# A change to a kernel

A Trainium2 kernel in raw Bass. Each change is traced through the code before it is run; then its result is given, and at the end why.

## The inputs

From the reference program:

~~~python
D_MODEL = 1024
BATCH = 1
SEQ = 1024
DEPTH = 2
DEC_BATCH = 1
DEC_SEQ = 64
PAST_LEN = 1024
CHUNK = 64
D_MIX = D_MODEL
A_WIDTH = D_MIX // 2
A_BLOCKS = 8
A_BLOCK_W = A_WIDTH // A_BLOCKS
CONV_W = 4
LRU_C = 8.0
B_HEAD_DIM = 64
B_WIDTH = D_MIX // 4
B_HEADS = B_WIDTH // B_HEAD_DIM
IDX_HEADS = 8
IDX_DIM = 32
TOPK_MAX = 256
C_HALF = 32
C_HEAD_DIM = 2 * C_HALF
C_WIDTH = D_MIX // 4
C_HEADS = C_WIDTH // C_HEAD_DIM
Q_BLOCK = 128
EPS = 1e-6
IN_SIZES = (A_WIDTH, A_WIDTH, B_WIDTH, B_WIDTH, B_WIDTH, B_WIDTH, IDX_HEADS * IDX_DIM, IDX_DIM, IDX_HEADS,
            C_WIDTH, C_WIDTH, C_WIDTH, C_WIDTH)
D_IN = sum(IN_SIZES)
kernel_name = 'hybrid_rglru_dsa_diffattn_stream_step'
~~~

The reference program's inputs, by name, type and shape:

~~~text
x_prompt: float32 [1, 1024, 1024]
x_sample: float32 [1, 64, 1024]
cache_a_conv: float32 [2, 1, 3, 512]
state_a_h: float32 [2, 1, 512]
cache_b_k: float32 [2, 1, 1024, 4, 64]
cache_b_v: float32 [2, 1, 1024, 4, 64]
cache_b_kidx: float32 [2, 1, 1024, 32]
cache_c_k: float32 [2, 1, 1024, 4, 64]
cache_c_v: float32 [2, 1, 1024, 4, 64]
norm_pre: float32 [2, 1024]
norm_post: float32 [2, 1024]
w_in: float32 [2, 1024, 3368]
w_out: float32 [2, 1024, 1024]
a_conv_w: float32 [2, 4, 512]
a_conv_b: float32 [2, 512]
a_rg_w: float32 [2, 8, 64, 64]
a_rg_b: float32 [2, 512]
a_in_w: float32 [2, 8, 64, 64]
a_in_b: float32 [2, 512]
a_lambda: float32 [2, 512]
c_lam_q1: float32 [2, 32]
c_lam_k1: float32 [2, 32]
c_lam_q2: float32 [2, 32]
c_lam_k2: float32 [2, 32]
c_subln: float32 [2, 64]
~~~

## The kernel

This version passes the check below. Parts that the changes do not touch are left out, as marked.

~~~python
import concourse.bass as bass
from concourse import mybir
from contextlib import ExitStack
DEPTH = 2
P = 128
DM = 1024
KT = DM // P
NPR, NSA = 1024, 64
N = NPR + NSA
NT = 9
SAMPLE = NT - 1
PAST = 1024
AW = 512
AJ = AW // P
TAPS = 4
AXW = (TAPS - 1) + NPR + (TAPS - 1) + NSA
ACW = AXW - (TAPS - 1)
AS0 = NPR + TAPS - 1
HB, DB = 4, 64
HC, DC = 4, 64
CHALF = 32
HI, DI = 8, 32
TOPK = 256
EPS = 1e-6
LRU_C = 8.0
BW = 256
UW = 256
BANK = 512
LOWEST = -3.4028234663852886e38
MASKED = -1e30
UNITS = ["iq", "ik", "ax0", "ax1", "ag0", "ag1", "ck", "cq", "bk", "bq", "bv", "bg", "cv", "cg"]
RING = 2
C_CONVW, C_CONVB, C_RB, C_IB, C_LAM, C_BUF, C_H0 = 0, 16, 20, 24, 28, 32, 44
C_GPRE, C_INIT, C_LAMV, C_SUB = 48, 56, 58, 58 + 4 * CHALF
C_N = C_SUB + DC
def rows(t):
    return P if t < SAMPLE else NSA
def width(t):
    return P * (t + 1) if t < SAMPLE else PAST + NSA
def pieces(w):
    return [(c, min(BANK, w - c)) for c in range(0, w, BANK)]
def even_pieces(w):
    n = -(-w // BANK)
    assert w % (2 * n) == 0 or w == PAST + NSA
    return [(c, BANK * i, min(-(-w // n) + -(-w // n) % 2, w - c)) for i, c in
            enumerate(range(0, w, -(-w // n) + -(-w // n) % 2))]
SCORED = [t for t in range(NT) if width(t) > TOPK]
SC0, _at = {}, 0
for _t in SCORED:
    SC0[_t] = _at
    _at += width(_t)
SCW = _at
IXW = SCW // 2 + N
ORDER = [0, 1, 2, SAMPLE, 3, 4, 5, 6, 7]
BITS = 31
SPLITS = [8, 8, BITS - 16]
def schedule():
    units = [(t, kind, h) for t in ORDER for kind in "CB" for h in range(4)]
    steps = []
    per = 8
    waiting = []
    def qk(i):
        return [("qk", i, m) for m in range(2 if units[i][1] == "C" else 1)]
    steps += qk(0)
    for i, (t, kind, h) in enumerate(units):
        nk = -(-width(t) // P)
        groups = [("tr", i, g) for g in range(-(-nk // 4))]
        nxt = qk(i + 1) if i + 1 < len(units) else []
        if nxt:
            steps.append(nxt.pop(0))
        if i:
            steps.append(("pv", i - 1))
        while groups or nxt:
            if groups:
                steps.append(groups.pop(0))
            if nxt:
                steps.append(nxt.pop(0))
        if i % per == 1 and i >= per:
            steps.append(("ytr", i // per - 1))
            waiting.append(i // per - 1)
        if i > per * (ORDER.index(SAMPLE) + 1) + 2 and i % per in (3, 5, 7) and waiting:
            steps.append(("proj", waiting.pop(0)))
    steps.append(("pv", len(units) - 1))
    steps.append(("ytr", NT - 1))
    for n in waiting + [NT - 1]:
        steps.append(("proj", n))
    return units, steps
ATT, STEPS = schedule()
SLOTJOBS = [("xt", t) for t in range(NT)] + [("fm", "iq", 0), ("fm", "iq", 1), ("fm", "ik", 0), ("iwt",), ("iw",)]
for _t in SCORED:
    SLOTJOBS += [("iqs", _t, 0), ("iqs", _t, 1)] if _t == SCORED[0] else []
    for _h in range(HI):
        SLOTJOBS.append(("ix", _t, _h))
        if _h in (3, 5) and _t != SCORED[-1]:
            SLOTJOBS.append(("iqs", SCORED[SCORED.index(_t) + 1], _h // 4))
SLOTJOBS += [("fm", u, s) for u in UNITS[2:6] for s in range(2)]
SLOTJOBS += [("ga", j, g) for j in range(AJ) for g in range(2)]
SLOTJOBS += [("fm", u, s) for u in UNITS[6:10] for s in range(2)]
TMG = [(0, 4), (4, 8), (8, 9)]
SLOTJOBS += [("tm", u, g) for u in UNITS[10:] for g in range(len(TMG))]
SLOTJOBS += [s for s in STEPS if s[0] in ("qk", "proj")]
SLOT = {k: n for n, k in enumerate(SLOTJOBS)}
UNIT_END = {u: ("fm", u, 1) for u in UNITS[:10]} | {u: ("tm", u, 2) for u in UNITS[10:]} | {"ik": ("iwt",)}
MAPS = [s for s in STEPS if s[0] == "qk"]
TJOB = {k: n for n, k in enumerate([s for s in STEPS if s[0] in ("tr", "ytr")])}
def groups_of(i):
    return -(-(-(-width(ATT[i][0]) // P)) // 4)
def build(nc, x0, w_in, acst, gate_w, npost, w_out, ckT, kidxT, vcache,
          y, o_k, o_ik, o_v, o_conv, o_h):
    f32, bf16, i32, u16 = mybir.dt.float32, mybir.dt.bfloat16, mybir.dt.int32, mybir.dt.uint16
    ALU = mybir.AluOpType
    ACT = mybir.ActivationFunctionType
    X = mybir.AxisListType.X
    ctx = ExitStack()
    with ctx:
        f32r = mybir.dt.float32r
        room = [nc.sbuf_base]
        def region(name, cols):
            at = (room[0] + 31) // 32 * 32
            room[0] = at + 4 * cols
            return nc.alloc_sbuf_tensor_at(name, [P, cols], f32, offset=at), at
        def rounded(name, cols, at):
            return nc.alloc_sbuf_tensor_at(name, [P, cols], f32r, offset=at)
        def sb(name, cols, dt=f32):
            at = (room[0] + 31) // 32 * 32
            room[0] = at + cols * (2 if dt == bf16 else 4)
            return nc.alloc_sbuf_tensor_at(name, [P, cols], dt, offset=at)
# ... lines 128 to 135 left out
        r_res, at_res = region("r_res", DM)
        gpost = sb("gpost", DM)
# ... lines 138 to 151 left out
        wo = r_xn[:, 0:KT * DM].rearrange("p (k n) -> p k n", k=KT)
        qk = r_qk[:, :].rearrange("p (c n) -> p c n", c=8)
# ... lines 154 to 164 left out
        yTb = r_ax[:, 0:4 * N].rearrange("p (c n) -> p c n", c=4)
        ag = r_ag[:, :].rearrange("p (j n) -> p j n", j=AJ)
# ... lines 167 to 176 left out
        qpb = r_sc[:, 4 * N:4 * N + 4 * P].rearrange("p (h c n) -> p h c n", h=2, c=2)
        ixh = r_ix[:, :].bitcast(bf16)
        unsel = {t: ixh[:, SC0[t]:SC0[t] + width(t)] for t in SCORED}
        eqs = ixh[:, SCW:SCW + N]
        eqn = r_ix[:, :].bitcast(u16)[:, SCW + N:SCW + 2 * N]
        sc = {t: r_sc[:, SC0[t]:SC0[t] + width(t)] for t in SCORED}
        ex = [r_sc[:, b * N:(b + 1) * N] for b in range(4)]
        ring = [r_w[:, b * KT * UW:(b + 1) * KT * UW].rearrange("p (k n) -> p k n", k=KT) for b in range(RING)]
        pT = [r_w[:, b * NT * P:(b + 1) * NT * P].rearrange("p (k n) -> p k n", k=NT) for b in range(2)]
        yt = [r_w[:, 2 * NT * P + b * 512:2 * NT * P + (b + 1) * 512] for b in range(2)]
        ysq = r_w[:, 2 * NT * P + 1024:2 * NT * P + 1024 + DC]
        mixsq = r_w[:, :].bitcast(bf16)[:, 2 * (2 * NT * P + 1024 + DC):2 * (2 * NT * P + 1024 + DC) + DM]
        wg = r_res[:, :].rearrange("p (j g n) -> p j g n", j=AJ, g=2)
        res = r_res
        ssx, rsx = sm[:, 0:NT], sm[:, 16:16 + NT]
        iw = sm[:, 32:32 + NT * HI].rearrange("p (t h) -> p t h", t=NT)
        cnt, need = sm[:, 104:111], sm[:, 112:119]
        bitf = sm[:, 120:121]
        sp4, nsp8 = sm[:, 124:128], sm[:, 220:224]
        spt = sm[:, 128:144].rearrange("p (a j) -> p a j", a=4)
        lams = sm[:, 144:148]
        nlam = sm[:, 148:149]
        negm = sm[:, 152:156]
        den = sm[:, 156:160]
        rden = sm[:, 160:164]
        mixc = sm[:, 164:166]
        msc, rsc = sm[:, 168:172], sm[:, 172:176]
        sso, rso = sm[:, 176:178], sm[:, 178:180]
        hl = sm[:, 184:192].rearrange("p (j g) -> p j g", j=AJ)
        cvl = sm[:, 192:216].rearrange("p (j g c) -> p j g c", j=AJ, g=2)
        lamp = sm[:, 216:217]
        v, smask, cb, kb = smi[:, 0:7], smi[:, 7:14], smi[:, 14:21], smi[:, 21:28]
        bitv = smi[:, 28:29]
        lamjunk = sb("lamjunk", CHALF)
        sub2 = sb("sub2", DC)
        ps = ctx.enter_context(nc.psum_tensor("ps", [P, 8 * BANK], f32))
        slot_ap = [ps[:, 0:3 * BANK], ps[:, 3 * BANK:6 * BANK]]
        tbank = ps[:, 6 * BANK:7 * BANK]
        obank = ps[:, 7 * BANK:7 * BANK + DC]
        SEMS = []
        def sem(name):
            s = ctx.enter_context(nc.semaphore(name))
            SEMS.append(s)
            return s
        filled = [sem("filled_a"), sem("filled_b")]
        drained = [sem("drained_a"), sem("drained_b")]
        t_filled, t_drained = sem("t_filled"), sem("t_drained")
        o_filled, o_drained = sem("o_filled"), sem("o_drained")
        x_in = [sem("x_in0"), sem("x_in1")]
        cst_in, wg_zero, wg_in = sem("cst_in"), sem("wg_zero"), sem("wg_in")
        w_ready = [sem("w_ready0"), sem("w_ready1")]
        ikc_in = sem("ikc_in")
        ss_ready, rs_ready, xs_ready = sem("ss_ready"), sem("rs_ready"), sem("xs_ready")
        rl_used = sem("rl_used")
        pads = sem("pads")
        conv_done, cvl_done = sem("conv_done"), sem("cvl_done")
        sp_e, sp_ready = sem("sp_e"), sem("sp_ready")
        dve_step, pool_step = sem("dve_step"), sem("pool_step")
        tanh_ready, ez_ready, ez1_ready = sem("tanh_ready"), sem("ez_ready"), sem("ez1_ready")
        ikf_ready, high_ready, kc_high, kc_low = sem("ikf_ready"), sem("high_ready"), sem("kc_high"), sem("kc_low")
        qc_ready, qb_ready, qp_zero = sem("qc_ready"), sem("qb_ready"), sem("qp_zero")
# ... lines 238 to 250 left out
        setup = ctx.enter_context(nc.semaphore("setup"))
        copied = [ctx.enter_context(nc.semaphore("copied%d" % t)) for t in range(NT)]
        with nc.Block() as block:
            @block.sync
            def _(sp):
                for t in range(NT):
                    sp.dma_start(y[P * t:P * t + rows(t), :], x0[P * t:P * t + rows(t), :]).then_inc(copied[t], 16)
            @block.vector
            def _(dve):
                dve.wait_ge(setup, 4)
                idr = r_xn[:, 0:P]
                nc.vector.tensor_copy(idr, ident[:, :]).then_inc(setup, 1)
                dve.wait_ge(setup, 5)
                fold = r_xn[:, P:P + DI]
                nc.vector.tensor_tensor(fold, idr[:, 0:DI], idr[:, DI:2 * DI], ALU.add).then_inc(setup, 1)
                dve.wait_ge(setup, 6)
                nc.vector.tensor_tensor(fold, fold, idr[:, 2 * DI:3 * DI], ALU.add).then_inc(setup, 1)
                dve.wait_ge(setup, 7)
                nc.vector.tensor_tensor(fold, fold, idr[:, 3 * DI:4 * DI], ALU.add).then_inc(setup, 1)
                dve.wait_ge(setup, 8)
                for n, m in enumerate((selh, sell)):
                    nc.vector.memset(m[:, :].bitcast(f32), 0.0).then_inc(setup, 1)
                    dve.wait_ge(setup, 9 + 3 * n)
                    for g in (n, n + 2):
                        nc.vector.tensor_copy(m[:, DI * g:DI * (g + 1)], fold).then_inc(setup, 1)
            @block.gpsimd
            def _(pool):
                nc.gpsimd.memset(ident[:, :], 0.0).then_inc(setup, 1)
                nc.gpsimd.memset(diagm[:, :], 0.0).then_inc(setup, 1)
                nc.gpsimd.memset(mhalf[:, :], -0.5)
                nc.gpsimd.memset(chunk[:, :], 0.0).then_inc(setup, 1)
                pool.wait_ge(setup, 3)
                nc.gpsimd.memset(chunk[0:64, 64:128], 1.0)
                nc.gpsimd.affine_select(out=ident[:, :], in_=ident[:, :], compare_op=ALU.not_equal, fill=1.0,
                                        base=0, pattern=[[-1, P]], channel_multiplier=1).then_inc(setup, 1)
                nc.gpsimd.affine_select(out=diagm[:, :], in_=diagm[:, :], compare_op=ALU.not_equal, fill=MASKED,
                                        base=0, pattern=[[-1, P]], channel_multiplier=1)
        def on_slot(key, w=3 * BANK, r=P):
            return slot_ap[SLOT[key] % 2][0:r, 0:w]
        def wait_filled(eng, key):
            n = SLOT[key]
            eng.wait_ge(filled[n % 2], n // 2 + 1)
        def wait_drained(eng, key):
            n = SLOT[key]
            eng.wait_ge(drained[n % 2], n // 2 + 1)
        def drains(ins, key):
            return ins.then_inc(drained[SLOT[key] % 2], 1)
        def tokens_ready(eng):
            wait_drained(eng, ("tm", UNITS[-1], 1))
            wait_drained(eng, ("tm", UNITS[-1], 2))
        def sample_v(kt, kind, h):
            col = {"B": 0, "C": 2}[kind] * BW + DB * h
            if kt < PAST // P:
                return vc[:, kt, (0 if kind == "B" else BW) + DB * h:(0 if kind == "B" else BW) + DB * (h + 1)], P
            return vg[0:NSA, SAMPLE, col:col + DB], NSA
        def evac_pT(eng, copy, i, g):
            t = ATT[i][0]
            r, w = rows(t), width(t)
            eng.wait_ge(t_filled, TJOB[("tr", i, g)] + 1)
            if i >= 2 and g == 0:
                eng.wait_ge(o_filled, i - 1)
# ... lines 312 to 316 left out
            if w % P and k1 < 4 * g + 4 and k1 == w // P:
                ins = copy(pT[i % 2][0:w % P, k1, 0:r], src[0:w % P, k1 - k0, 0:r])
            ins.then_inc(t_drained, 1)
        def combine(dve, link, i, f):
            t, kind, h = ATT[i]
# ... lines 322 to 324 left out
            for m in range(maps):
                wait_drained(dve, ("qk", i, m))
            d = [den[0:r, (f + m) % 4:(f + m) % 4 + 1] for m in range(2)]
            rr = [rden[0:r, 2 * (i % 2) + m:2 * (i % 2) + m + 1] for m in range(2)]
# ... lines 329 to 337 left out
        def divide(dve, i, link):
            t, kind, h = ATT[i]
            n, r = i // 8, rows(t)
            vec = nc.vector
            dve.wait_ge(o_filled, i + 1)
            if n >= 2 and kind == "C" and h == 0:
                dve.wait_ge(t_filled, TJOB[("ytr", n - 2)] + 1)
            if kind == "C" and h == 0 and n >= 1:
                dve.wait_ge(y_ready, 2 * n - 1)
            col = (BW if kind == "C" else 0) + DC * h
            yy = yt[n % 2][0:r, col:col + DC]
            vec.tensor_scalar(yy, obank[0:r, :], rden[0:r, 2 * (i % 2):2 * (i % 2) + 1], None,
                              ALU.mult).then_inc(o_drained, 1)
            dve.wait_ge(o_drained, i + 1)
            if kind == "C":
                vec.scalar_tensor_tensor(ysq[0:r, :], yy, 1.0 / DC, yy, ALU.mult, ALU.mult,
                                         accum_out=msc[0:r, h:h + 1]).then_inc(yh_ready, 1)
        with nc.Fori(0, DEPTH) as layer:
            with nc.Block() as block:
                @block.sync
                def _(sp):
                    def load_x(t):
                        r0 = P * t
                        if t >= 2:
                            sp.wait_ge(xs_ready, t - 1)
                        sp.wait_ge(copied[t], 16)
                        sp.dma_start(xt[t % 2][0:rows(t), :], y[r0:r0 + rows(t), :]).then_inc(x_in[t % 2], 16)
                    def load_unit(u):
                        if u >= RING:
                            wait_filled(sp, UNIT_END[UNITS[u - RING]])
                        sp.dma_start(ring[u % RING], w_in[layer, u]).then_inc(w_ready[u % RING], 16)
# ... lines 369 to 378 left out
                    for half in range(2):
                        hp = slice(64 * half, 64 * half + 64)
                        sp.dma_start(wg[hp, :, :, 64 * half:64 * half + 64], gate_w[layer, half])\
                          .then_inc(wg_in, 16)
                    sp.dma_start(gpost[:, :], npost[layer]).then_inc(gpost_in, 16)
                    load_unit(2)
                    sp.wait_ge(ikf_ready, 1)
# ... lines 386 to 405 left out
                    def finish(n):
                        t = ORDER[n]
                        r, r0 = rows(t), P * t
                        if n >= 1:
                            sp.wait_ge(res_ready, n)
                        sp.dma_start(xres[0:r, :], y[r0:r0 + r, :]).then_inc(xres_in, 16)
                    def store(n):
                        t = ORDER[n]
                        r, r0 = rows(t), P * t
                        sp.wait_ge(res_ready, n + 1)
                        sp.dma_start(y[r0:r0 + r, :], res[0:r, :]).then_inc(y_stored, 16)
# ... lines 417 to 427 left out
                def _(pool):
                    steps = [0]
                    def link(ins):
                        steps[0] += 1
                        ins.then_inc(pool_step, 1)
                        pool.wait_ge(pool_step, steps[0])
                    nc.gpsimd.memset(r_res[:, :], 0.0).then_inc(wg_zero, 1)
                    for t in range(NT):
                        r = rows(t)
                        pool.wait_ge(ss_ready, t + 1)
                        link(nc.gpsimd.tensor_scalar(rsx[0:r, t:t + 1], ssx[0:r, t:t + 1], 1.0 / DM, EPS,
                                                     ALU.mult, ALU.add))
                        nc.gpsimd.tensor_tensor(rsx[0:r, t:t + 1], rsx[0:r, t:t + 1], mhalf[0:r, 0:1],
                                                ALU.pow).then_inc(rs_ready, 1)
                    pool.wait_ge(cst_in, 16)
                    link(nc.gpsimd.tensor_scalar(sub2[:, :], cst[:, C_SUB:C_SUB + DC],
                                                 cst[:, C_INIT + 1:C_INIT + 2], None, ALU.mult))
                    wait_drained(pool, ("fm", "ax1", 0))
                    wait_drained(pool, ("fm", "ax1", 1))
                    for j in range(AJ):
                        nc.gpsimd.tensor_copy(cvl[:, j, 0, :], ax[j][:, NPR:NPR + 3])
                        ins = nc.gpsimd.tensor_copy(cvl[:, j, 1, :], ax[j][:, AXW - 3:AXW])
                    ins.then_inc(cvl_done, 1)
                    for j in range(AJ):
                        wait_drained(pool, ("ga", j, 1))
                        nc.gpsimd.tensor_tensor(ac[j], ac[j], tw[2 * (j % 2) + 1], ALU.mult).then_inc(gx_done, 1)
                        q = ax[j][:, 0:ACW]
                        pool.wait_ge(tanh_ready, j + 1)
                        nc.gpsimd.tensor_scalar(q, q, 1.0, None, ALU.add).then_inc(ez1_ready, 1)
                        pool.wait_ge(ez1_ready, j + 1)
                        nc.gpsimd.tensor_tensor(q, q, tw[2 * (j % 2)], ALU.mult).then_inc(decay_done, 1)
                    pool.wait_ge(gx_done, AJ)
                    pool.wait_ge(root_ready, 1)
                    for j in range(AJ):
                        nc.gpsimd.tensor_tensor(ac[j], ac[j], tw[j], ALU.mult).then_inc(u_ready, 1)
                    for j in range(AJ):
                        pool.wait_ge(h_ready, 2 * j + 2)
                        if j == 0:
                            wait_drained(pool, ("fm", "ag1", 0))
                            wait_drained(pool, ("fm", "ag1", 1))
                        nc.gpsimd.tensor_tensor(ag[:, j, 0:NPR], ag[:, j, 0:NPR], tw[j][:, 0:NPR], ALU.mult)
                        nc.gpsimd.tensor_tensor(ag[:, j, NPR:N], ag[:, j, NPR:N], tw[j][:, AS0:ACW],
                                                ALU.mult).then_inc(ya_ready, 1)
                    pool.wait_ge(sel_ready, len(SCORED))
                    nc.gpsimd.memset(qpc, 0.0)
                    nc.gpsimd.memset(qpb, 0.0).then_inc(qp_zero, 1)
                    pool.wait_ge(qp_zero, 1)
                    for key in (("fm", "cq", 0), ("fm", "cq", 1), ("fm", "bq", 0), ("fm", "bq", 1)):
                        wait_drained(pool, key)
                    def pad_c(n):
                        t, r = ORDER[n], rows(ORDER[n])
                        if n:
                            wait_filled(pool, ("qk", 8 * n - 5, 1))
                        for g in range(4):
                            rg = slice(CHALF * g, CHALF * (g + 1))
                            ins = nc.gpsimd.tensor_copy(qpc[rg, g // 2, g % 2, :, 0:r],
                                                        qk[rg, QK0["cq"]:QK0["cq"] + 2, P * t:P * t + r])
                            if g < 3:
                                link(ins)
                        ins.then_inc(qc_ready, 1)
                        pool.wait_ge(qc_ready, n + 1)
                    def pad_b(n):
                        t, r = ORDER[n], rows(ORDER[n])
                        if n:
                            wait_filled(pool, ("qk", 8 * n - 1, 0))
                        for g in range(2):
                            rg = slice(DB * g, DB * (g + 1))
                            ins = nc.gpsimd.tensor_copy(qpb[rg, g, :, 0:r],
                                                        qk[rg, QK0["bq"]:QK0["bq"] + 2, P * t:P * t + r])
                            if g < 1:
                                link(ins)
                        ins.then_inc(qb_ready, 1)
                        pool.wait_ge(qb_ready, n + 1)
                    pad_c(0)
                    pad_b(0)
                    for s in STEPS:
# ... lines 504 to 508 left out
                        if s[0] == "pv":
# ... lines 510 to 513 left out
                            yy = yt[n % 2]
                            pool.wait_ge(o_drained, s[1] + 1)
                            if kind == "C":
                                pool.wait_ge(yh_ready, HC * (n + 1))
                                link(nc.gpsimd.tensor_scalar(rsc[0:r, :], msc[0:r, :], EPS, None, ALU.add))
                                link(nc.gpsimd.tensor_tensor(rsc[0:r, :], rsc[0:r, :], mhalf[0:r, :], ALU.pow))
                                c3 = yy[0:r, BW:2 * BW].rearrange("p (h d) -> p h d", h=HC)
                                g3 = vg[0:r, t, 3 * BW:4 * BW].rearrange("p (h d) -> p h d", h=HC)
                                if n == 0:
                                    tokens_ready(pool)
                                link(nc.gpsimd.tensor_tensor(
                                    c3, c3, rsc[0:r, :].unsqueeze(2).to_broadcast([r, HC, DC]), ALU.mult))
                                link(nc.gpsimd.tensor_tensor(
                                    c3, c3, sub2[0:r, :].unsqueeze(1).to_broadcast([r, HC, DC]), ALU.mult))
                                nc.gpsimd.tensor_tensor(c3, c3, g3, ALU.mult).then_inc(y_ready, 1)
                            else:
                                nc.gpsimd.tensor_tensor(yy[0:r, 0:BW], yy[0:r, 0:BW], vg[0:r, t, BW:2 * BW],
                                                        ALU.mult).then_inc(y_ready, 1)
                        elif s[0] == "proj":
                            n = s[1]
                            t = ORDER[n]
                            r = rows(t)
                            b = n % 2
                            pool.wait_ge(sso_ready, n + 1)
                            link(nc.gpsimd.tensor_scalar(rso[0:r, b:b + 1], sso[0:r, b:b + 1], 1.0 / DM, EPS,
                                                         ALU.mult, ALU.add))
                            nc.gpsimd.tensor_tensor(rso[0:r, b:b + 1], rso[0:r, b:b + 1], mhalf[0:r, 0:1],
                                                    ALU.pow).then_inc(rso_ready, 1)
                            wait_drained(pool, s)
                            pool.wait_ge(xres_in, 16 * (n + 1))
                            nc.gpsimd.tensor_tensor(res[0:r, :], res[0:r, :], xres[0:r, :], ALU.add)\
                              .then_inc(res_ready, 1)
                @block.scalar
                def _(act):
                    for t in range(NT):
                        r = rows(t)
                        act.wait_ge(x_in[t % 2], 16 * (t // 2 + 1))
                        if t:
                            act.wait_ge(ss_ready, t)
                        nc.scalar.activation(xsq[0:r, :], xt[t % 2][0:r, :], ACT.Square,
                                             accum_out=ssx[0:r, t:t + 1]).then_inc(ss_ready, 1)
# ... lines 555 to 594 left out
                    def stack_out(t, half):
                        key = ("iqs", t, half)
                        r = rows(t)
                        wait_filled(act, key)
                        if t in SCORED[2:] and half == 0:
                            wait_filled(act, ("ix", SCORED[SCORED.index(t) - 2], HI - 1))
                        src = on_slot(key).rearrange("p (g n) -> p g n", g=3)[:, 0:2, 0:2 * r]\
                            .rearrange("p g (c n) -> p g c n", c=2)
                        drains(nc.scalar.activation(iqs4[SCORED.index(t) % 2][:, 2 * half:2 * half + 2, :, 0:r], src,
                                                    ACT.Copy), key)
# ... lines 605 to 632 left out
                    for j in range(AJ):
                        b = 2 * (j % 2)
                        for g, dst in enumerate((tw[b], tw[b + 1])):
                            key = ("ga", j, g)
                            if j >= 2:
                                act.wait_ge(decay_done if g == 0 else gx_done, j - 1)
                            wait_filled(act, key)
                            bias = cst[:, (C_RB, C_IB)[g] + j:(C_RB, C_IB)[g] + j + 1]
# ... lines 641 to 658 left out
                    for u in UNITS[10:]:
                        for g, (t0, t1) in enumerate(TMG):
# ... lines 661 to 669 left out
                            drains(nc.scalar.activation(vg[0:r, t0:t1, c:c + BW], src, fn), key)
                    act.wait_ge(sel_ready, len(SCORED))
                    nmap = 0
                    for s in STEPS:
                        if s[0] == "qk":
# ... lines 675 to 679 left out
                            if i >= 2:
                                last = TJOB[("tr", i - 2, groups_of(i - 2) - 1)]
                                act.wait_ge(t_filled, last + 1)
                            ins = nc.scalar.activation(ex[2 * (i % 2) + m][0:r, 0:w], on_slot(s, w, r), ACT.Exp,
                                                       bias=negm[0:r, c:c + 1], accum_out=den[0:r, c:c + 1])
                            drains(ins, s)
                            nmap += 1
                        elif s[0] == "tr" and ATT[s[1]][1] == "C":
                            i, g = s[1], s[2]
                            evac_pT(act, nc.scalar.copy, i, g)
                        elif s[0] == "ytr":
                            n = s[1]
                            t = ORDER[n]
                            r = rows(t)
                            act.wait_ge(t_filled, TJOB[s] + 1)
                            src = tbank.rearrange("p (c n) -> p c n", c=4)[:, :, 0:r]
                            nc.scalar.activation(yTb[:, :, P * t:P * t + r], src, ACT.Copy).then_inc(t_drained, 1)
                        elif s[0] == "proj":
                            n = s[1]
                            r = rows(ORDER[n])
                            wait_filled(act, s)
                            if n >= 1:
                                act.wait_ge(sso_ready, n)
                            if n >= 2:
                                act.wait_ge(rso_ready, n - 1)
                            nc.scalar.activation(mixsq[0:r, :], on_slot(s, DM, r), ACT.Square,
                                                 accum_out=sso[0:r, n % 2:n % 2 + 1]).then_inc(sso_ready, 1)
                @block.vector
                def _(dve):
                    steps = [0]
                    def link(ins):
                        steps[0] += 1
                        ins.then_inc(dve_step, 1)
                        dve.wait_ge(dve_step, steps[0])
                    vec = nc.vector
                    dve.wait_ge(cst_in, 16)
                    for q in range(2):
                        a = cst[:, C_LAMV + 2 * q * CHALF:C_LAMV + (2 * q + 1) * CHALF]
# ... lines 718 to 723 left out
                    def scale_x(t):
                        r = rows(t)
                        dve.wait_ge(rs_ready, t + 1)
                        if t >= 2:
                            n = SLOT[("xt", t - 2)]
                            dve.wait_ge(filled[n % 2], n // 2 + 1)
                        vec.tensor_scalar(xs[t % 2][0:r, :], xt[t % 2][0:r, :], rsx[0:r, t:t + 1], None,
                                          ALU.mult).then_inc(xs_ready, 1)
# ... lines 732 to 797 left out
                    def count(bound, last_inc):
                        for c, t in enumerate(SCORED):
                            b = bound if isinstance(bound, float) else bound[0:rows(t), c:c + 1]
                            ins = vec.tensor_scalar(unsel[t][0:rows(t), :], sc[t][0:rows(t), :], b, None,
                                                    ALU.is_ge, ALU.add, accum_out=cnt[0:rows(t), c:c + 1])
                        return ins
# ... lines 804 to 810 left out
                    def search(rounds):
                        base = steps[0]
                        per = 4
                        with dve.Fori(0, rounds) as i:
                            vec.scalar_tensor_tensor(cb, v, bitv, smask, ALU.bitwise_or, ALU.bitwise_xor)\
                               .then_inc(dve_step, 1)
                            dve.wait_ge(dve_step, i * per + (base + 1))
                            count(cb.bitcast(f32), None).then_inc(dve_step, 1)
                            dve.wait_ge(dve_step, i * per + (base + 2))
                            vec.tensor_scalar(kb, cnt, float(TOPK), bitf, ALU.is_ge, ALU.mult).then_inc(dve_step, 1)
                            dve.wait_ge(dve_step, i * per + (base + 3))
                            vec.tensor_tensor(v, v, kb, ALU.bitwise_or)
                            vec.tensor_scalar(bitv, bitf, 0.5, None, ALU.mult)
                            vec.tensor_scalar(bitf, bitf, 0.5, None, ALU.mult).then_inc(dve_step, 1)
                            dve.wait_ge(dve_step, i * per + (base + 4))
                        steps[0] = base + per * rounds
                    search(SPLITS[0])
# ... lines 828 to 883 left out
                    for s in STEPS:
# ... lines 885 to 895 left out
                               .then_inc(negm_ready, 1)
                            nmap += 1
                        elif s[0] == "tr":
                            i, g = s[1], s[2]
                            if g == 0 and i == len(ATT) - 1:
                                combine(dve, link, i, first[i])
                            if ATT[i][1] == "B":
                                evac_pT(dve, vec.tensor_copy, i, g)
                            if g == 0 and i >= 1:
                                divide(dve, i - 1, link)
                        elif s[0] == "pv" and s[1] == len(ATT) - 1:
                            divide(dve, s[1], link)
                        elif s[0] == "proj":
                            n = s[1]
                            r = rows(ORDER[n])
                            dve.wait_ge(rso_ready, n + 1)
                            if n == 0:
                                dve.wait_ge(gpost_in, 16)
                            else:
                                dve.wait_ge(y_stored, 16 * n)
                            drains(vec.scalar_tensor_tensor(res[0:r, :], on_slot(s, DM, r), rso[0:r, n % 2:n % 2 + 1],
                                                            gpost[0:r, :], ALU.mult, ALU.mult), s)
                @block.tensor
                def _(pe):
                    def wait_free(key):
                        n = SLOT[key]
                        if n >= 2:
                            pe.wait_ge(drained[n % 2], n // 2)
                    def fills(ins, key):
                        ins.then_inc(filled[SLOT[key] % 2], 1)
                    for t in range(NT):
                        r = rows(t)
                        key = ("xt", t)
                        wait_free(key)
                        pe.wait_ge(xs_ready, t + 1)
                        for k in range(KT):
                            ins = nc.tensor.transpose(on_slot(key)[:, P * k:P * k + r], xs[t % 2][0:r, P * k:P * (k + 1)],
                                                      ident[0:r, 0:r])
                        fills(ins, key)
                    def unit_in(u):
                        n = UNITS.index(u)
                        pe.wait_ge(w_ready[n % RING], 16 * (n // RING + 1))
                        return ring[n % RING]
                    def channels(u, s):
                        key = ("fm", u, s)
                        w = unit_in(u)
                        wait_free(key)
                        for c0, cn in pieces(N):
                            for k in range(KT):
                                ins = nc.tensor.matmul(on_slot(key)[:, c0:c0 + cn], w[:, k, P * s:P * (s + 1)],
                                                       xnT[:, k, c0:c0 + cn], start=(k == 0), stop=(k == KT - 1))
                        fills(ins, key)
                    wait_drained(pe, ("xt", NT - 2))
                    wait_drained(pe, ("xt", NT - 1))
                    channels("iq", 0)
                    channels("iq", 1)
# ... lines 952 to 959 left out
                    wait_free(("iw",))
                    wait_drained(pe, ("iwt",))
                    for t in range(NT):
                        ins = nc.tensor.transpose(on_slot(("iw",))[0:rows(t), HI * t:HI * (t + 1)],
                                                  iwT[:, P * t:P * t + rows(t)], ident[0:HI, 0:HI])
                    fills(ins, ("iw",))
                    def stack(t, half):
                        key = ("iqs", t, half)
                        r = rows(t)
                        wait_free(key)
                        for g in (2 * half, 2 * half + 1):
                            rg = slice(DI * g, DI * (g + 1))
                            b0 = BANK * (g % 2)
                            for n, m in enumerate((selh, sell)):
                                ins = nc.tensor.matmul(on_slot(key)[:, b0:b0 + 2 * r], m[rg, :],
                                                       iq3[n][rg, :, P * t:P * t + r], start=(n == 0), stop=(n == 1))
                        fills(ins, key)
                    pe.wait_ge(setup, 14)
                    for key in (("fm", "iq", 0), ("fm", "iq", 1), ("fm", "ik", 0)):
                        wait_drained(pe, key)
                    pe.wait_ge(kc_low, 1)
                    for t in SCORED:
                        r, w = rows(t), width(t)
                        if t == SCORED[0]:
                            stack(t, 0)
                            stack(t, 1)
                        wait_drained(pe, ("iqs", t, 0))
                        wait_drained(pe, ("iqs", t, 1))
                        for h in range(HI):
                            key = ("ix", t, h)
# ... lines 990 to 1007 left out
                    for u in UNITS[2:6]:
                        channels(u, 0)
                        channels(u, 1)
                    pe.wait_ge(wg_in, 32)
                    for j in range(AJ):
                        pe.wait_ge(conv_done, j + 1)
# ... lines 1014 to 1037 left out
                    for s in STEPS:
                        if s[0] == "qk":
# ... lines 1040 to 1042 left out
                            if t == SAMPLE and not seen_sample:
                                pe.wait_ge(kc_in, 32)
                                seen_sample = True
                            wait_free(s)
# ... lines 1047 to 1050 left out
                            if h == 0 and m == 0:
                                pe.wait_ge(qc_ready if kind == "C" else qb_ready, i // 8 + 1)
                            cc = (2 if kind == "C" else 0) + h // 2
                            masked = unsel.get(t) if kind == "B" else None
                            if masked is not None:
                                pe.wait_ge(sel_ready, SCORED.index(t) + 1)
                            parts = pieces(w)
                            if t < SAMPLE and masked is None:
# ... lines 1059 to 1076 left out
                        elif s[0] == "tr":
# ... lines 1078 to 1081 left out
                            if n:
                                pe.wait_ge(t_drained, n)
                            if g == 0:
                                pe.wait_ge(comb_ready, i + 1)
                            for k in range(4 * g, min(4 * g + 4, -(-w // P))):
                                kn = min(P, w - P * k)
# ... lines 1088 to 1090 left out
                        elif s[0] == "pv":
                            i = s[1]
                            t, kind, h = ATT[i]
                            r, w = rows(t), width(t)
                            pe.wait_ge(t_drained, TJOB[("tr", i, groups_of(i) - 1)] + 1)
                            if i:
                                pe.wait_ge(o_drained, i)
                            nk = -(-w // P)
                            for k in range(nk):
# ... lines 1100 to 1105 left out
                                                       start=(k == 0), stop=(k == nk - 1))
                            ins.then_inc(o_filled, 1)
                        elif s[0] == "ytr":
                            n = s[1]
                            t = ORDER[n]
                            r = rows(t)
                            pe.wait_ge(t_drained, TJOB[s])
                            pe.wait_ge(y_ready, 2 * n + 2)
                            for c in range(4):
                                ins = nc.tensor.transpose(tbank[:, P * c:P * c + r],
                                                          yt[n % 2][0:r, P * c:P * (c + 1)], ident[0:r, 0:r])
                            ins.then_inc(t_filled, 1)
                        else:
                            n = s[1]
                            t = ORDER[n]
                            r = rows(t)
                            wait_free(s)
                            pe.wait_ge(t_drained, TJOB[("ytr", n)] + 1)
                            if n == 0:
                                pe.wait_ge(wo_in, 16)
                                pe.wait_ge(ya_ready, AJ)
                            for c0, cn in pieces(DM):
                                for k in range(KT):
                                    yk = ag[:, k, :] if k < AJ else yTb[:, k - AJ, :]
                                    ins = nc.tensor.matmul(on_slot(s)[0:r, c0:c0 + cn], yk[:, P * t:P * t + r],
                                                           wo[:, k, c0:c0 + cn], start=(k == 0), stop=(k == KT - 1))
                            fills(ins, s)
            nums = sorted(s.num for s in SEMS)
            nc.sync.sem_clear(range(nums[0], nums[-1] + 1))
            nc.all_engine_barrier()
def kernel(x_prompt, x_sample, cache_a_conv, state_a_h, cache_b_k, cache_b_v, cache_b_kidx, cache_c_k, cache_c_v,
           norm_pre, norm_post, w_in, w_out, a_conv_w, a_conv_b, a_rg_w, a_rg_b, a_in_w, a_in_b, a_lambda,
           c_lam_q1, c_lam_k1, c_lam_q2, c_lam_k2, c_subln):
    import math
    import numpy as np
    import concourse.bacc as bacc
    from concourse.bass_utils import run_bass_kernel_spmd
    L = DEPTH
    f = np.float32
# ... lines 1145 to 1151 left out
    def cols(name):
        a, n = col[name]
        return w[..., a:a + n]
# ... lines 1155 to 1162 left out
    def channels(a, n):
        return np.asarray(a).reshape(L, n, AJ, P).transpose(0, 3, 1, 2)
# ... lines 1165 to 1176 left out
    def heads_first(a):
        return np.asarray(a).reshape(L, PAST, 2, P).transpose(0, 3, 2, 1)
# ... lines 1179 to 1194 left out
    args = [nc.dram_tensor(n, a.shape, mybir.dt.float32, kind="ExternalInput").ap() for n, a in arrays.items()]
    args += [nc.dram_tensor(n, s, mybir.dt.float32, kind="ExternalOutput").ap() for n, s in outs.items()]
# ... lines 1197 to 1205 left out
    def group(g):
        s = slice(0, NPR) if g == 0 else slice(NPR, N)
        return [c(o_conv[g]), c(o_h[g]), c(o_k[0][:, None, s]), c(o_v[0][:, None, s]), c(o_ik[:, None, s]),
                c(o_k[1][:, None, s]), c(o_v[1][:, None, s])]
    return tuple([c(y[None, 0:NPR]), c(y[None, NPR:N])] + group(0) + group(1))
~~~

## The check

Each version is built for the chip and then run in the instruction-level simulator with its race detector on. The run must end, and the outputs must be finite and agree with the reference within bounds. A version can fail by a data race, a semaphore race, a deadlock, NaN or inf, wrong values, a read of memory that it has not written, or a refusal by the build. The simulator fills memory that was never written with NaN and refuses most reads of bytes that still belong to an earlier tile.

## Change 1, to the kernel above

~~~diff
--- before.py
+++ after.py
@@ -51,39 +51,52 @@
     _at += width(_t)
 SCW = _at
 IXW = SCW // 2 + N
-ORDER = [0, 1, 2, SAMPLE, 3, 4, 5, 6, 7]
+ORDER = [2, SAMPLE, 0, 1, 3, 4, 5, 6, 7]
 BITS = 31
 SPLITS = [8, 8, BITS - 16]
+FIRST_PROJ = 3
+YTR = 2
 def schedule():
     units = [(t, kind, h) for t in ORDER for kind in "CB" for h in range(4)]
     steps = []
     per = 8
     waiting = []
+    finish = []
     def qk(i):
         return [("qk", i, m) for m in range(2 if units[i][1] == "C" else 1)]
+    def some_proj():
+        if not waiting:
+            return []
+        n, q = waiting.pop(0)
+        return [("proj", n, q)] + ([("square", n)] if q == 3 else [])
     steps += qk(0)
     for i, (t, kind, h) in enumerate(units):
         nk = -(-width(t) // P)
         groups = [("tr", i, g) for g in range(-(-nk // 4))]
         nxt = qk(i + 1) if i + 1 < len(units) else []
-        if nxt:
-            steps.append(nxt.pop(0))
+        fill = some_proj() if i >= per * (ORDER.index(SAMPLE) + 1) + FIRST_PROJ else []
+        steps += nxt[:1]
         if i:
             steps.append(("pv", i - 1))
-        while groups or nxt:
-            if groups:
-                steps.append(groups.pop(0))
-            if nxt:
-                steps.append(nxt.pop(0))
-        if i % per == 1 and i >= per:
+        steps += nxt[1:] + fill + groups[:1]
+        if finish and finish[0][1] <= i:
+            steps.append(("rows", finish.pop(0)[0]))
+        if fill and fill[-1][0] == "square":
+            finish.append((fill[-1][1], i + 1))
+        steps += groups[1:]
+        if i % per == YTR and i >= per:
             steps.append(("ytr", i // per - 1))
-            waiting.append(i // per - 1)
-        if i > per * (ORDER.index(SAMPLE) + 1) + 2 and i % per in (3, 5, 7) and waiting:
-            steps.append(("proj", waiting.pop(0)))
+            waiting += [(i // per - 1, q) for q in range(4)]
     steps.append(("pv", len(units) - 1))
+    steps += [("rows", n) for n, _ in finish]
+    while waiting:
+        f = some_proj()
+        steps += f + ([("rows", f[-1][1])] if len(f) > 1 else [])
     steps.append(("ytr", NT - 1))
-    for n in waiting + [NT - 1]:
-        steps.append(("proj", n))
+    waiting += [(NT - 1, q) for q in range(4)]
+    while waiting:
+        f = some_proj()
+        steps += f + ([("rows", f[-1][1])] if len(f) > 1 else [])
     return units, steps
 ATT, STEPS = schedule()
 SLOTJOBS = [("xt", t) for t in range(NT)] + [("fm", "iq", 0), ("fm", "iq", 1), ("fm", "ik", 0), ("iwt",), ("iw",)]
@@ -98,7 +111,7 @@
 SLOTJOBS += [("fm", u, s) for u in UNITS[6:10] for s in range(2)]
 TMG = [(0, 4), (4, 8), (8, 9)]
 SLOTJOBS += [("tm", u, g) for u in UNITS[10:] for g in range(len(TMG))]
-SLOTJOBS += [s for s in STEPS if s[0] in ("qk", "proj")]
+SLOTJOBS += [s for s in STEPS if s[0] == "qk"]
 SLOT = {k: n for n, k in enumerate(SLOTJOBS)}
 UNIT_END = {u: ("fm", u, 1) for u in UNITS[:10]} | {u: ("tm", u, 2) for u in UNITS[10:]} | {"ik": ("iwt",)}
 MAPS = [s for s in STEPS if s[0] == "qk"]
@@ -186,8 +199,10 @@
         yt = [r_w[:, 2 * NT * P + b * 512:2 * NT * P + (b + 1) * 512] for b in range(2)]
         ysq = r_w[:, 2 * NT * P + 1024:2 * NT * P + 1024 + DC]
         mixsq = r_w[:, :].bitcast(bf16)[:, 2 * (2 * NT * P + 1024 + DC):2 * (2 * NT * P + 1024 + DC) + DM]
+        mixsq2 = mixsq.rearrange("p (s b) -> p s b", s=2)
         wg = r_res[:, :].rearrange("p (j g n) -> p j g n", j=AJ, g=2)
         res = r_res
+        res2, gpost2 = (a[:, :].rearrange("p (s b) -> p s b", s=2) for a in (r_res, gpost))
         ssx, rsx = sm[:, 0:NT], sm[:, 16:16 + NT]
         iw = sm[:, 32:32 + NT * HI].rearrange("p (t h) -> p t h", t=NT)
         cnt, need = sm[:, 104:111], sm[:, 112:119]
@@ -213,6 +228,7 @@
         slot_ap = [ps[:, 0:3 * BANK], ps[:, 3 * BANK:6 * BANK]]
         tbank = ps[:, 6 * BANK:7 * BANK]
         obank = ps[:, 7 * BANK:7 * BANK + DC]
+        mixb = ps[:, 2 * BANK:4 * BANK].rearrange("p (s b) -> p s b", s=2)
         SEMS = []
         def sem(name):
             s = ctx.enter_context(nc.semaphore(name))
@@ -222,6 +238,7 @@
         drained = [sem("drained_a"), sem("drained_b")]
         t_filled, t_drained = sem("t_filled"), sem("t_drained")
         o_filled, o_drained = sem("o_filled"), sem("o_drained")
+        mix_filled, mix_drained = sem("mix_filled"), sem("mix_drained")
         x_in = [sem("x_in0"), sem("x_in1")]
         cst_in, wg_zero, wg_in = sem("cst_in"), sem("wg_zero"), sem("wg_in")
         w_ready = [sem("w_ready0"), sem("w_ready1")]
@@ -286,7 +303,10 @@
                 nc.gpsimd.affine_select(out=diagm[:, :], in_=diagm[:, :], compare_op=ALU.not_equal, fill=MASKED,
                                         base=0, pattern=[[-1, P]], channel_multiplier=1)
         def on_slot(key, w=3 * BANK, r=P):
-            return slot_ap[SLOT[key] % 2][0:r, 0:w]
+            slot = slot_ap[SLOT[key] % 2][0:r, :]
+            if key[0] == "qk" and ATT[key[1]][0] != SAMPLE and SLOT[key] % 2:
+                slot = slot[:, BANK:]
+            return slot[:, 0:min(w, slot.shape[1])]
         def wait_filled(eng, key):
             n = SLOT[key]
             eng.wait_ge(filled[n % 2], n // 2 + 1)
@@ -529,17 +549,19 @@
                             else:
                                 nc.gpsimd.tensor_tensor(yy[0:r, 0:BW], yy[0:r, 0:BW], vg[0:r, t, BW:2 * BW],
                                                         ALU.mult).then_inc(y_ready, 1)
-                        elif s[0] == "proj":
+                        elif s[0] == "square":
                             n = s[1]
-                            t = ORDER[n]
-                            r = rows(t)
+                            r = rows(ORDER[n])
                             b = n % 2
                             pool.wait_ge(sso_ready, n + 1)
                             link(nc.gpsimd.tensor_scalar(rso[0:r, b:b + 1], sso[0:r, b:b + 1], 1.0 / DM, EPS,
                                                          ALU.mult, ALU.add))
                             nc.gpsimd.tensor_tensor(rso[0:r, b:b + 1], rso[0:r, b:b + 1], mhalf[0:r, 0:1],
                                                     ALU.pow).then_inc(rso_ready, 1)
-                            wait_drained(pool, s)
+                        elif s[0] == "rows":
+                            n = s[1]
+                            r = rows(ORDER[n])
+                            pool.wait_ge(mix_drained, n + 1)
                             pool.wait_ge(xres_in, 16 * (n + 1))
                             nc.gpsimd.tensor_tensor(res[0:r, :], res[0:r, :], xres[0:r, :], ALU.add)\
                               .then_inc(res_ready, 1)
@@ -694,15 +716,15 @@
                             act.wait_ge(t_filled, TJOB[s] + 1)
                             src = tbank.rearrange("p (c n) -> p c n", c=4)[:, :, 0:r]
                             nc.scalar.activation(yTb[:, :, P * t:P * t + r], src, ACT.Copy).then_inc(t_drained, 1)
-                        elif s[0] == "proj":
+                        elif s[0] == "square":
                             n = s[1]
                             r = rows(ORDER[n])
-                            wait_filled(act, s)
+                            act.wait_ge(mix_filled, n + 1)
                             if n >= 1:
                                 act.wait_ge(sso_ready, n)
                             if n >= 2:
                                 act.wait_ge(rso_ready, n - 1)
-                            nc.scalar.activation(mixsq[0:r, :], on_slot(s, DM, r), ACT.Square,
+                            nc.scalar.activation(mixsq2[0:r, :, :], mixb[0:r, :, :], ACT.Square,
                                                  accum_out=sso[0:r, n % 2:n % 2 + 1]).then_inc(sso_ready, 1)
                 @block.vector
                 def _(dve):
@@ -905,7 +927,7 @@
                                 divide(dve, i - 1, link)
                         elif s[0] == "pv" and s[1] == len(ATT) - 1:
                             divide(dve, s[1], link)
-                        elif s[0] == "proj":
+                        elif s[0] == "rows":
                             n = s[1]
                             r = rows(ORDER[n])
                             dve.wait_ge(rso_ready, n + 1)
@@ -913,8 +935,9 @@
                                 dve.wait_ge(gpost_in, 16)
                             else:
                                 dve.wait_ge(y_stored, 16 * n)
-                            drains(vec.scalar_tensor_tensor(res[0:r, :], on_slot(s, DM, r), rso[0:r, n % 2:n % 2 + 1],
-                                                            gpost[0:r, :], ALU.mult, ALU.mult), s)
+                            vec.scalar_tensor_tensor(res2[0:r, :, :], mixb[0:r, :, :],
+                                                            rso[0:r, n % 2:n % 2 + 1], gpost2[0:r, :, :],
+                                                     ALU.mult, ALU.mult).then_inc(mix_drained, 1)
                 @block.tensor
                 def _(pe):
                     def wait_free(key):
@@ -1115,21 +1138,29 @@
                                 ins = nc.tensor.transpose(tbank[:, P * c:P * c + r],
                                                           yt[n % 2][0:r, P * c:P * (c + 1)], ident[0:r, 0:r])
                             ins.then_inc(t_filled, 1)
-                        else:
-                            n = s[1]
+                        elif s[0] == "proj":
+                            n, part = s[1], s[2]
                             t = ORDER[n]
                             r = rows(t)
-                            wait_free(s)
-                            pe.wait_ge(t_drained, TJOB[("ytr", n)] + 1)
-                            if n == 0:
+                            if part == 0:
+                                if n:
+                                    pe.wait_ge(mix_drained, n)
+                                else:
+                                    last = 8 * ORDER.index(SAMPLE) + 7
+                                    wait_drained(pe, ("qk", last, 0))
+                                    wait_drained(pe, ("qk", last - 1, 0))
+                                pe.wait_ge(t_drained, TJOB[("ytr", n)] + 1)
+                            if n == 0 and part == 0:
                                 pe.wait_ge(wo_in, 16)
                                 pe.wait_ge(ya_ready, AJ)
-                            for c0, cn in pieces(DM):
-                                for k in range(KT):
-                                    yk = ag[:, k, :] if k < AJ else yTb[:, k - AJ, :]
-                                    ins = nc.tensor.matmul(on_slot(s)[0:r, c0:c0 + cn], yk[:, P * t:P * t + r],
-                                                           wo[:, k, c0:c0 + cn], start=(k == 0), stop=(k == KT - 1))
-                            fills(ins, s)
+                            c0, k0 = BANK * (part // 2), KT // 2 * (part % 2)
+                            for k in range(k0, k0 + KT // 2):
+                                yk = ag[:, k, :] if k < AJ else yTb[:, k - AJ, :]
+                                ins = nc.tensor.matmul(mixb[0:r, part // 2, :],
+                                                       yk[:, P * t:P * t + r], wo[:, k, c0:c0 + BANK],
+                                                       start=(k == 0), stop=(k == KT - 1))
+                            if part == 3:
+                                ins.then_inc(mix_filled, 1)
             nums = sorted(s.num for s in SEMS)
             nc.sync.sem_clear(range(nums[0], nums[-1] + 1))
             nc.all_engine_barrier()
~~~

### Trace

1. Hunks in order.
   - `ORDER` puts tile 2 first and SAMPLE second. `FIRST_PROJ` and `YTR` are new.
   - `schedule()` splits each projection into four parts, adds the steps `square` and `rows`, puts the second qk map before the first `tr`, and moves `ytr` to i % 8 == 2.
   - `SLOTJOBS` loses the proj jobs.
   - New views are `mixsq2`, `res2`, `gpost2`, and `mixb` over PSUM banks 2 and 3.
   - New semaphores are `mix_filled` and `mix_drained`.
   - `on_slot` moves odd non-sample qk jobs to banks 4 and 5.
   - Pool: the proj branch becomes `square` (makes rso) and `rows` (adds xres).
   - ACT: `square` reads `mixb`. DVE: `rows` reads `mixb`, writes `res2`, increments `mix_drained`.
   - PE: proj part q writes bank q // 2 of `mixb`; part 3 increments `mix_filled`.

2. PSUM layout. Slot a is banks 0 to 2, slot b banks 3 to 5, and `mixb` takes banks 2 and 3. Does a qk job overlap `mixb`? A non-sample width is at most 1024, so an even job fills banks 0 and 1. An odd one starts at `slot[:, BANK:]`, banks 4 and 5. Sample jobs (width 1088) need three banks, hence can touch 2 or 3. They are units 8 to 15. The first projection, part 0 with n = 0, waits `wait_drained` on `("qk", 15, 0)` and `("qk", 14, 0)`. Units 12 to 15 are kind B with one map each, so these two jobs are consecutive slot numbers and cover both slots. Each drain comes from the last reader, the Exp. The overlap is closed by these two waits, since later qk jobs are all non-sample.

3. Accumulation. Parts 0 and 1 run k = 0..3 and 4..7 into bank 2 with `start` at k = 0 only; parts 2 and 3 do the same in bank 3. Other matmuls come in between, but to other banks. The Trainium skill's PSUM page says that a first matmul clears the bits of its own 2 KiB bank on the quadrants it writes, so the groups do not disturb each other.

4. New operands. `mixb[0:r, :, :]` is [r, 2, 512] fp32 over two adjacent banks, read by ACT and DVE, both of which can read PSUM. DVE has one PSUM tensor input (`gpost2` is in SBUF). `mixsq2`, `res2` and `gpost2` are views with the same 2 × 512 split of 1024 columns. The shapes agree, and no SBUF is added.

5. `ytr` at i % 8 == 2. For n = 0 it stands in iteration 10. It needs `y_ready` 2, which hangs on `divide(7)`, done by DVE at `("tr", 8, 0)`, two iterations earlier. Iteration 10 is kind C. `divide` for n >= 2 waits for `ytr` n - 2, in iteration 8(n-1)+2, well before. This move raises no cycle.

6. Moving qk(i+1, 1) ahead of `("tr", i, 0)`. For C after C, its `wait_free` needs the Exp of (i, 1). ACT reaches that one iteration earlier, and its own wait is on the last `tr` of i - 2, issued on PE in iteration i - 2. The comb_ready line before `tr` depends on `combine`, whose call for most units is left out; the printed part shows nothing against it.

7. When do projections run? `ORDER.index(SAMPLE)` is 1, so `fill` starts at i >= 8 * 2 + 3 = 19. `waiting` receives (0, 0..3) in iteration 10 and (1, 0..3) in iteration 18. At i = 19 it holds eight entries, and one is popped per iteration:
   - 19: proj(0,0); 20: proj(0,1); 21: proj(0,2).
   - 22: proj(0,3) and square(0); `finish` gets (0, 23) after this iteration's test of `finish`.
   - 23: `fill` is proj(1,0).

8. Iteration 23 by hand. The order appended is `nxt[:1]` = qk(24,0), pv(22), then `nxt[1:] + fill + groups[:1]` = qk(24,1), proj(1,0), tr(23,0). Only then does `finish[0][1] <= i` (23 <= 23) append rows(0). PE, DVE, ACT and Pool walk `STEPS` in this one order.

9. Is the PE held at proj(1,0)? Part 0 with n = 1 runs `pe.wait_ge(mix_drained, n)`, so it needs `mix_drained` >= 1. The only increment is in the DVE branch `s[0] == "rows"`, `.then_inc(mix_drained, 1)`. The first of these is rows(0). So PE cannot pass proj(1,0) until DVE has done rows(0). PE's tr(23,0) is behind that wait.

10. Can DVE reach rows(0) before tr(23,0) is done on PE? DVE meets its own branch for `("tr", 23, 0)` first. Unit 23 has 23 % 8 = 7, which in `for kind in "CB" for h in range(4)` is kind B, h = 3. So `if ATT[i][1] == "B": evac_pT(dve, vec.tensor_copy, i, g)` runs, and its first printed wait is `eng.wait_ge(t_filled, TJOB[("tr", i, g)] + 1)`. `t_filled` counts one per `tr` or `ytr` job on PE, in STEPS order, so this value needs PE's tr(23,0) itself. Earlier jobs cannot supply the count.

11. The cycle: PE at proj(1,0) waits for `mix_drained` 1; DVE, which would give it at rows(0), waits in tr(23,0) for `t_filled`; PE issues tr(23,0) only after proj(1,0). Does another engine break it? ACT and Pool increment neither semaphore. In a C iteration ACT would evacuate and DVE would only run `divide`, which needs `o_filled` from pv(22), already issued; but this iteration is B. Both queues take waits in program order, so the cycle holds on every timing.

12. Does anything stop PE or DVE earlier? rows(0) itself would also need `rso_ready` 1: ACT's square(0) waits `mix_filled` 1 from proj(0,3) in iteration 22, which PE passes. DVE's tr(22, g) needs PE's tr(22, g), after proj(0,3), whose part has no wait. Iterations 19 to 22 therefore proceed. The wait of proj(0,0) on `ya_ready` rests on work before the attention; the load of `wo`, on which `wo_in` rests, is left out.

13. Remaining places. Pool's `rows` replaces `wait_drained(pool, s)` with `mix_drained` n + 1, which orders the add after DVE's write of `res`. DVE's write of `res` still waits `y_stored`. `mixb` reuse is guarded by `mix_drained`, which follows the square through rso_ready. The left-out SP lines that call `finish`, which fetches xres, and those that fetch the sample caches could not be checked against the new `ORDER`.

14. Weighing. The bank sharing, accumulation and operands show no fault in the printed lines. The cycle of step 11 involves only printed waits, lies in layer 0 and does not depend on timing. The forecast is a deadlock between PE and DVE at unit 23.

Verdict before the run: it deadlocks (chance of passing: 3 in 100).

### Result

The version deadlocked.

~~~text
DeadlockException: Deadlock detected!
simulate(): machine quiescent with 5 timeline(s) still parked — deadlock:
  Core 0: DVE waits for PE, PE waits for DVE.
  The program has branches, so an instruction said to be still to come may never run.
  Core 0: DVE is stuck at I-2577 (EventSemaphore, just before kernel.py:336): t_filled (Sem104) is 41 and must be >= 42. PE I-4589 (Matmult, kernel.py:1111) adds 1 on each pass of its loop, and PE is stuck in that loop at I-5079; 128 more instructions would add to it.
  Core 0: PE is stuck at I-5079 (EventSemaphore, just before kernel.py:1159): mix_drained (Sem109) is 0 and must be >= 1. DVE I-2584 (TensorScalarPtr, kernel.py:938) would add 1, but comes 4 instructions after I-2577, where DVE is stuck; 8 more instructions would add to it.
  Core 0: SP is stuck at I-355 (DMACopy, kernel.py:436): res_ready (Sem158) is 0 and must be >= 1. PL I-594 (TensorTensor, kernel.py:566) would add 1, but comes 1 instruction after I-593, where PL is stuck; 8 more instructions would add to it.
  Core 0: PL is stuck at I-593 (EventSemaphore, just before kernel.py:566): mix_drained (Sem109) is 0 and must be >= 1. DVE I-2584 (TensorScalarPtr, kernel.py:938) would add 1, but comes 4 instructions after I-2577, where DVE is stuck; 8 more instructions would add to it.
  Core 0: ACT is stuck at I-1329 (EventSemaphore, just before kernel.py:705): negm_ready (Sem151) is 38 and must be >= 39. DVE I-2217 (TensorReduce, kernel.py:917) adds 1 on each pass of its loop, and DVE is stuck in that loop at I-2577; 107 more instructions would add to it.
~~~

## Trying a fix

Step 11's cycle: PE stops at line 1159 with `mix_drained` 0 of 1; DVE stops at line 336 with `t_filled` 41 of 42, the count of `tr(23,0)`. `rows` must precede that iteration's first `tr`; emitting it there leaves the projections where the change put them.

~~~diff
--- before.py
+++ after.py
@@ -79,10 +79,10 @@
         if i:
             steps.append(("pv", i - 1))
-        steps += nxt[1:] + fill + groups[:1]
+        steps += nxt[1:] + fill
         if finish and finish[0][1] <= i:
             steps.append(("rows", finish.pop(0)[0]))
         if fill and fill[-1][0] == "square":
             finish.append((fill[-1][1], i + 1))
-        steps += groups[1:]
+        steps += groups
         if i % per == YTR and i >= per:
             steps.append(("ytr", i // per - 1))
~~~

At unit 23 DVE now meets `rows(0)` before `tr(23,0)`; it needs `rso_ready` from iteration 22, so `mix_drained` can reach 1 and PE can go on. `rows(1)` at unit 27 is covered too, and `rows(7)` precedes `proj(8,0)`. The order of PE's own jobs and the semaphore totals stay. The main risk is a fault in left-out SP or cache lines that the deadlock hid, in later tiles, layer 1 or the final values. Chance of passing: 77 in 100.

The patched version passed the check.

The run confirms that the cycle is gone and that both layers end with outputs within bounds; the patched version was not run on a chip. The patch cures the fault. It gives up only the place of `rows` behind the first `tr` on DVE. "`rows` must precede that iteration's first `tr`" is too strong: with `fill` after `groups[:1]`, `proj(1,0)` would come behind `tr(23,0)`, which also breaks the cycle.

## Why change 1 failed

The deciding rule follows from the code: a wait whose increment comes later in the walk cannot be met if the incrementing engine must first wait, directly or through another engine, for work that the waiting engine does only after that wait. Before the change each `proj` was one step, whose DVE read drained its slot before any later `tr` in `STEPS`. A chip would hang too: the Trainium skill's hang page names unsatisfiable semaphore waits. Not run on a chip.

The trace in hindsight. The forecast was right. Steps 8 to 11 decided it: the appended order in iteration 23, the kind of unit 23, and the wait that only tr(23,0) can meet. Step 12's doubt about an earlier stop is settled: PE did reach proj(1,0), so the waits on `wo_in` and `ya_ready` were met. Step 6 names only ACT's wait on `tr`, though the message shows that the Exp also waits for `negm_ready` from DVE. It left `combine` open, and step 13 left the SP lines open; the patched version, with the same `ORDER` and the same place for the qk maps, passed, so neither held a second fault that the check finds.

To carry over. When a change splits a step into parts that several engines walk in one shared list, check for each new wait that the step giving its increment comes earlier in that list or, if it comes later, that no step between makes the incrementing engine wait, directly or through another engine, for work that the waiting engine does only after the new wait. A wait for work that it did earlier, such as `divide`'s for `pv(22)`, does no harm.
